# A change to a kernel

A Trainium2 kernel in Tile. Each change is traced through the code before it is run; then its result is given, and at the end why.

## The inputs

From the reference program:

~~~python
D_MODEL = 1024
BATCH = 1
SEQ = 512
DEPTH = 1
R_HEADS = 8
R_HEAD_DIM = 64
R_WIDTH = R_HEADS * R_HEAD_DIM
DECAY_LORA = 64
ICLR_LORA = 64
GATE_LORA = 160
LNX_EPS = 64e-5
R_COLS = 3 * R_WIDTH + DECAY_LORA + ICLR_LORA + GATE_LORA
N_Q_HEADS = 8
N_KV_HEADS = 2
GQA = N_Q_HEADS // N_KV_HEADS
HEAD_DIM = 64
N_WIDTH = N_Q_HEADS * HEAD_DIM
KV_WIDTH = N_KV_HEADS * HEAD_DIM
N_COLS = N_WIDTH + 6 * KV_WIDTH + 3 * N_Q_HEADS
CMP_BLOCK = 32
CMP_STRIDE = 16
CMP_HIDDEN = 256
SEL_BLOCK = 64
SEL_TOPK = 16
WINDOW = 512
Q_BLOCK = 128
ROPE_THETA = 500000.0
ROT_DIM = HEAD_DIM // 4
IN_COLS = R_COLS + N_COLS
MIX_WIDTH = R_WIDTH + N_WIDTH
D_FF = ((8 * D_MODEL + 3 * 256 - 1) // (3 * 256)) * 256
NORM_EPS = 1e-6
MASK = -1e30
FORCE = 1e6
kernel_name = "hymba_rwkv7_nsa_hybrid_layer"
~~~

The reference program's inputs, by name, type and shape:

~~~text
x: float32 [1, 512, 1024]
positions: int32 [1, 512]
norm_mix: float32 [1, 1024]
w_in: float32 [1, 1024, 3128]
mu_shift: float32 [1, 1824]
w0: float32 [1, 512]
w2: float32 [1, 64, 512]
a0: float32 [1, 512]
a2: float32 [1, 64, 512]
g2: float32 [1, 160, 512]
k_k: float32 [1, 512]
k_a: float32 [1, 512]
r_k: float32 [1, 8, 64]
lnx_w: float32 [1, 512]
lnx_b: float32 [1, 512]
pe_k: float32 [1, 32, 64]
wk1: float32 [1, 2048, 256]
bk1: float32 [1, 256]
wk2: float32 [1, 256, 64]
pe_v: float32 [1, 32, 64]
wv1: float32 [1, 2048, 256]
bv1: float32 [1, 256]
wv2: float32 [1, 256, 64]
w_out: float32 [1, 1024, 1024]
norm_ffn: float32 [1, 1024]
w_gate: float32 [1, 1024, 2816]
w_up: float32 [1, 1024, 2816]
w_down: float32 [1, 2816, 1024]
norm_final: float32 [1024]
~~~

## The kernel

This version passes the check below. Parts that the changes do not touch are left out, as marked.

~~~python
import math
from contextlib import ExitStack
import concourse.bass as bass
import concourse.tile as tile
from concourse import mybir
from concourse._compat import with_exitstack
F32 = mybir.dt.float32
F32R = mybir.dt.float32r
BF16 = mybir.dt.bfloat16
I32 = mybir.dt.int32
AF = mybir.ActivationFunctionType
OP = mybir.AluOpType
AX = mybir.AxisListType
PSUM = bass.MemoryType.PSUM
S, D = 512, 1024
NT, KB = S // 128, D // 128
RW, NW = 512, 512
RCOLS, INC = 1824, 3128
DFF = 2816
HD = 64
NCH = S // 64
EPS, LNX_EPS = 1e-6, 64e-5
MASK = -1e30
DECAY = math.exp(-0.5)
INV_FREQ = [1.0, 0.1939227432012558, 0.03760603070259094, 0.007292664609849453, 0.0014142135623842478,
            0.00027424818836152554, 5.3182957344688475e-05, 1.0313385246263351e-05]
TWO_PI = 6.283185
def turn_parts(n, bits=12):
    from fractions import Fraction
    pi = Fraction(314159265358979323846264338327950288419716939937510582097494459, 10 ** 62)
    rest, parts, unit = 1 / (2 * pi), [], Fraction(1, 2 ** 14)
    for _ in range(n):
        q = int(rest / unit)
        parts.append(float(q * unit))
        rest -= q * unit
        unit /= 2 ** bits
    return parts
@with_exitstack
def hybrid_layer(ctx: ExitStack, tc: tile.TileContext, x, positions, norm_mix, w_in, mu_shift, w0, w2, a0, a2,
                 g2, k_k, k_a, r_k, lnx_w, lnx_b, pe_k, wk1, bk1, wk2, pe_v, wv1, bv1, wv2, w_out, norm_ffn,
                 w_gate, w_up, w_down, norm_final, out):
    nc = tc.nc
    PE, DVE, ACT, POOL = nc.tensor, nc.vector, nc.scalar, nc.gpsimd
    sb = ctx.enter_context(tc.tile_pool(name="sb", bufs=1))
    pp = ctx.enter_context(tc.tile_pool(name="pp", bufs=1, space=PSUM))
    PS_BUFS = {"mm": 3, "s": 2, "pt": 2, "o": 1}
    def ps(tag, shape=(128, 512), dtype=F32):
        return pp.tile(list(shape), dtype, name="ps_" + tag, tag=tag, bufs=PS_BUFS[tag])
    SB_BUFS = {"L": 4, "b8": 6, "t4": 3, "t2": 5, "t2r": 1, "wraw": 2, "whi": 2, "wlo": 2}
    def st(shape, tag, bufs=1, dtype=F32):
        return sb.tile(list(shape), dtype, name=tag, tag=tag, bufs=SB_BUFS.get(tag, bufs))
    xf = x.rearrange("b s d -> (b s) d")
    of = out.rearrange("b s d -> (b s) d")
    w_in, w_out, w_gate, w_up, w_down = (w.rearrange("l a b -> (l a) b") for w in (w_in, w_out, w_gate, w_up, w_down))
    def bcast_row(v):
        return bass.AP(tensor=v.tensor, offset=v.offset, ap=[[0, 128], [1, D]])
    def load(src, n):
        b = src.shape[0] // 128
        raw = st([128, 2048], "wraw")[:, 0:b * n].rearrange("p (k n) -> p k n", n=n)
        nc.sync.dma_start(raw, src.rearrange("(k p) n -> p k n", p=128))
        return raw
    kvw = RCOLS + NW
    ident = st([128, 128], "ident")
    POOL.memset(ident, 1.0)
    POOL.affine_select(ident, ident, pattern=[[1, 128]], compare_op=OP.is_equal, fill=0.0, base=0, channel_multiplier=-1)
    eps_t = st([128, 2], "eps")
    POOL.memset(eps_t[:, 0:1], EPS)
    POOL.memset(eps_t[:, 1:2], LNX_EPS)
    xt = st([128, NT, D], "L")
    gain = st([128, D], "t4")
    nc.sync.dma_start(xt[:, 0], xf[0:128])
    nc.sync.dma_start(gain, bcast_row(norm_mix))
# ... lines 73 to 75 left out
    raw1 = load(w_in[:, 1536:1792], 256)
    def split(src, hi, lo):
        ACT.activation(hi, src, AF.Copy)
        DVE.tensor_sub(lo, src, hi.bitcast(F32))
    def parts(raw):
        b, n = raw.shape[1:]
        hi = st([128, 2048], "whi", 2, F32R)
        lo = st([128, 2048], "wlo", 2, F32R)
        v = [t[:, 0:b * n].rearrange("p (k n) -> p k n", n=n) for t in (hi, lo)]
        with tc.high_priority():
            for k in range(0, b, max(b // 2, 1)):
                e = k + max(b // 2, 1)
                split(raw[:, k:e], v[0][:, k:e], v[1][:, k:e])
        return v
    def weights(src, n):
        return parts(load(src, n))
    def mm3(o, lh, ll, rh, rl, start, stop):
        PE.matmul(o, lh, rh, start=start, stop=False)
        PE.matmul(o, lh, rl, start=False, stop=False)
        PE.matmul(o, ll, rh, start=False, stop=stop)
    def rstd_of(src, tag):
        junk = st([128, D], "t2", dtype=BF16)
        ss = st([128, 3], tag + "ss", 4)
        ACT.activation(junk, src, AF.Square, accum_out=ss[:, 0:1])
        ACT.activation(ss[:, 1:2], ss[:, 0:1], AF.Sqrt, scale=1.0 / D, bias=eps_t[:, 0:1])
        DVE.reciprocal(ss[:, 2:3], ss[:, 1:2])
        return ss[:, 2:3]
    def norm_transposed(src, gain, hT, lT):
        xn2 = st([128, 2, D], "b8")
        for t in range(NT):
# ... lines 106 to 125 left out
    rows, per, posf4 = scr[0:64, 0:128], scr[0:32, 128:256], scr[0:4, 256:384]
# ... lines 127 to 129 left out
    at = 0
# ... lines 131 to 154 left out
    POOL.affine_select(negb, negb, pattern=[[-1, 128]], compare_op=OP.is_ge, fill=MASK, base=0, channel_multiplier=1)
# ... lines 156 to 166 left out
    POOL.affine_select(cvalid, cvalid, pattern=[[128, NT], [-16, 32]], compare_op=OP.is_ge, fill=0.0, base=-31, channel_multiplier=1)
# ... lines 168 to 188 left out
    pt = ps("pt")
# ... lines 190 to 194 left out
    def col(name, i):
        return cs[:, row0[name] + i:row0[name] + i + 1]
# ... lines 197 to 209 left out
    invf = st([128, 8], "invf")
# ... lines 211 to 214 left out
    POOL.tensor_scalar(y_, ang, 4097.0, None, op0=OP.mult)
# ... lines 216 to 219 left out
    def mod(v, magic):
        POOL.tensor_scalar(z_, v, magic, None, op0=OP.add)
        POOL.tensor_scalar(t_, z_, -magic, None, op0=OP.add)
        POOL.tensor_sub(v, v, t_)
    ONE = 1.5 * 2.0 ** 23
# ... lines 225 to 233 left out
    POOL.tensor_scalar(cosf, acc, 0.25, None, op0=OP.add)
    mod(cosf, ONE)
    rope = st([128, 2, 5, 16], "rope")
# ... lines 237 to 244 left out
    def proj_tile(w, c0, m=128):
        p = ps("mm")
        for k in range(KB):
            mm3(p[0:m], w[0][:, k, c0:c0 + m], w[1][:, k, c0:c0 + m], xh[:, k], xl[:, k], k == 0, k == KB - 1)
        return p
    def proj_tok(w, t):
        n = w[0].shape[2]
        p = ps("mm")
        sl = slice(t * 128, (t + 1) * 128)
        for k in range(KB):
            mm3(p[:, 0:n], xh[:, k, sl], xl[:, k, sl], w[0][:, k], w[1][:, k], k == 0, k == KB - 1)
        return p[:, 0:n]
    def mix(p, j, o, m=128):
        tm = st([128, S + 1], "t2")
        POOL.memset(tm[0:m, 0:1], 0.0)
        ACT.activation(tm[0:m, 1:S + 1], p[0:m], AF.Copy, scale=cs[0:m, j:j + 1])
        DVE.scalar_tensor_tensor(o, p[0:m], omu[0:m, j:j + 1], tm[0:m, 0:S], op0=OP.mult, op1=OP.add)
    def rotate(o, src, tab, n, scale=1.0):
        m = src.shape[0]
        ACT.activation(o[:, :, 16:64], src[:, :, 16:64], AF.Copy, scale=scale)
        ta = st([128, 8, 16], "rot", 2)[0:m, 0:n]
        tb = st([128, 8, 16], "rot", 2)[0:m, 0:n]
        cosv, sinv = tab
        DVE.tensor_mul(ta, src[:, :, 0:16], cosv[:, None, :].to_broadcast([m, n, 16]))
        for a in (0, 8):
            DVE.tensor_mul(tb[:, :, a:a + 8], src[:, :, 8 - a:16 - a], sinv[:, None, a:a + 8].to_broadcast([m, n, 8]))
        POOL.tensor_add(o[:, :, 0:16], ta, tb)
    def ch(v):
        return v.rearrange("p (c t) -> p c t", t=64)
    T = {}
# ... lines 275 to 303 left out
        T.update(cum=sig, ah=ah, gl=gl)
    def job_tail(w):
# ... lines 306 to 310 left out
        gates = st([128, NT, 24], "gates")
        p = ps("pt")
# ... lines 313 to 315 left out
        T.update(gt=gt, gates=gates)
# ... lines 317 to 322 left out
        dend = st([128, 4, NCH], "dend")
        DVE.tensor_copy(dend, ep[:, :, :, 64])
        T.update(ep=ep, em=em, dend=dend)
    def head_rows(src, i, tag):
        p = ps(tag, (128, NT, 2))
        for t in range(NT):
            PE.matmul(p[:, t], src[:, t * 128:t * 128 + 128], ones2[:, 0:128:64], start=True, stop=True)
        return p
    def job_k(half):
        def f(w):
            if half == 0:
                T["rar"] = st([128, 4, 2, S], "L")
                T["tb"] = st([128, 2, 4, S], "L")
                T["rk"] = st([128, 4, S], "b8")
                T["rb"] = st([128, 4, S], "b8")
            ep, em, ah = T["ep"], T["em"], T["ah"]
            for j in range(2):
                i = half * 2 + j
                kx, sq, kn, tk = (T["tb"][:, i % 2, n] for n in range(4))
                mix(proj_tile(w, j * 128), 4 + i, kx)
                ACT.activation(sq, kx, AF.Square, scale=col("k_k", i))
                p = head_rows(sq, i, "s")
                rn = st([128, NT, 2], "rn", 2)
                DVE.tensor_scalar(rn, p, 1e-24, None, op0=OP.max)
                ACT.activation(rn, rn, AF.Sqrt)
                DVE.reciprocal(rn, rn)
                rx = sq.rearrange("p (t q d) -> p t q d", t=NT, q=2)
                ACT.activation(rx, rn[:, :, :, None].to_broadcast([128, NT, 2, 64]), AF.Copy)
                p = ps("s")
                for t in range(NT):
                    PE.transpose(p[:, t * 128:t * 128 + 128], rx[:, t].rearrange("p q d -> p (q d)"), ident)
                DVE.scalar_tensor_tensor(kn, kx, col("k_k", i), p, op0=OP.mult, op1=OP.mult)
                DVE.tensor_mul(ch(T["rar"][:, i, 0]), ch(kn), ep[:, i, :, 0:64])
                bt = sq
                DVE.scalar_tensor_tensor(bt, kn, -1.0, ah[:, i], op0=OP.mult, op1=OP.mult)
                DVE.tensor_mul(T["rb"][:, i], bt, em[:, i])
                POOL.tensor_scalar(tk, ah[:, i], col("k_a", i), oka[:, i:i + 1], op0=OP.mult, op1=OP.add)
                POOL.tensor_mul(tk, tk, kx)
                POOL.tensor_mul(T["rk"][:, i], tk, em[:, i])
        return f
    def job_r(half):
        def f(w):
            for j in range(2):
                i = half * 2 + j
                rx = st([128, S], "t2")
                mix(proj_tile(w, j * 128), i, rx)
                DVE.tensor_mul(ch(T["rar"][:, i, 1]), ch(rx), T["ep"][:, i, :, 1:65])
            if half == 1:
                solve()
        return f
    def solve():
        rar, rb = T["rar"], T["rb"]
        abc = st([128, NT, 8, 2, 64], "L")
        for t in range(NT):
            for par in range(2):
                p = ps("s", (128, 4, 128))
                q = slice(par * 64, par * 64 + 64)
                for i in range(4):
                    for c in range(2):
                        s0 = t * 128 + c * 64
                        PE.matmul(p[c * 64:c * 64 + 64, i], rb[q, i, s0:s0 + 64], rar[q, i, :, s0:s0 + 64], start=True, stop=True)
                DVE.tensor_mul(abc[:, t].rearrange("p (i q) a s -> p i q (a s)", q=2)[:, :, par], p,
                               amask.rearrange("p a s -> p (a s)")[:, None, :].to_broadcast([128, 4, 128]))
        blk = st([128, 32, 32], "t4")
        for q in range(4):
            nc.sync.dma_start(dblk[32 * q:32 * q + 32].rearrange("m s t -> s m t"),
                              abc[32 * q:32 * q + 32].rearrange("p t h a s -> p (t h) a s")[:, :, 0, 32 * (q % 2):32 * (q % 2) + 32])
        nc.sync.dma_start(blk, dblk)
        inv = st([128, 32, 32], "t4")
        POOL.memset(inv, 0.0)
        invd = inv.rearrange("p a b -> p (a b)")
        POOL.memset(bass.AP(tensor=invd.tensor, offset=invd.offset, ap=[list(invd.ap[0]), [33, 32]]), 1.0)
        tsol = st([128, 256], "t2")
        for s in range(31):
            n = 31 - s
            tv = tsol[:, 0:(s + 1) * n].rearrange("p (a b) -> p a b", b=n)
            DVE.tensor_mul(tv, inv[:, 0:s + 1, s:s + 1].to_broadcast([128, s + 1, n]),
                           blk[:, s:s + 1, s + 1:32].to_broadcast([128, s + 1, n]))
            DVE.tensor_add(inv[:, 0:s + 1, s + 1:32], inv[:, 0:s + 1, s + 1:32], tv)
        nc.sync.dma_start(dinv, inv)
        T["abc"] = abc
    def job_v(half):
        def f(w):
            if half == 0:
                T["rv"] = st([128, 4, S], "b8")
            for j in range(2):
                i = half * 2 + j
                mix(proj_tile(w, j * 128), 8 + i, T["rv"][:, i])
        return f
    def job_kv(b):
        def f(w):
            if b == 0:
                kvtok = st([128, 2, NT, 2, 2, 64], "b8")
                T["ktok"], T["vtok"] = kvtok[:, 0], kvtok[:, 1]
            for t in range(NT):
                p = proj_tok(w, t).rearrange("p (h d) -> p h d", d=64)
                for o, h0 in ((T["ktok"], 0), (T["vtok"], 2)):
                    rotate(o[:, t, b], p[:, h0:h0 + 2], (rope[:, 0, t], rope[:, 1, t]), 2)
        return f
    def job_q(half):
        def f(w):
            if half == 0:
                T["qtok"] = st([128, NT, 8, 64], "b8")
            for t in range(NT):
                p = proj_tok(w, t).rearrange("p (h d) -> p h d", d=64)
                rotate(T["qtok"][:, t, half * 4:half * 4 + 4], p, (ropeq[:, 0, t], ropeq[:, 1, t]), 4, 0.125)
        return f
    dr = ctx.enter_context(tc.tile_pool(name="dr", bufs=1, space=bass.MemoryType.DRAM))
    dblk = dr.tile([128, 32, 32], F32, name="dblk")
    dinv = dr.tile([128, 32, 32], F32, name="dinv")
    def cols(c0, n=256):
        return lambda: load(w_in[:, c0:c0 + n], n)
    def load_tail():
        raw = st([128, 2048], "wraw")[:, 0:448].rearrange("p (k n) -> p k n", n=56)
        nc.sync.dma_start(raw[:, :, 0:32], w_in[:, 1792:1824].rearrange("(k p) n -> p k n", p=128))
        nc.sync.dma_start(raw[:, :, 32:56], w_in[:, 3104:3128].rearrange("(k p) n -> p k n", p=128))
        return raw
    jobs = [(None, job_cmp), (None, job_lat), (load_tail, job_tail),
            (cols(512), job_k(0)), (cols(768), job_k(1)), (cols(0), job_r(0)), (cols(256), job_r(1)),
            (cols(1024), job_v(0)), (cols(1280), job_v(1)),
# ... lines 443 to 445 left out
    for n, (_, f) in enumerate(jobs):
        if n + 2 < len(jobs):
            raws.append(jobs[n + 2][0]())
        wn = parts(raws.pop(0)) if n + 1 < len(jobs) else None
        f(w)
        w = wn
    xk = T["xk"]
    hidT = st([128, 2, 2, 64], "hidT")
    for a, (w1, b1) in enumerate(((wk1, "bk1"), (wv1, "bv1"))):
        win = st([128, 16, 2, 32], "t4")
        POOL.memset(win[:, :, :, 31], 0.0)
        for j in range(16):
            DVE.tensor_scalar(win[:, j, :, 0:31], xk[:, a, :, j:j + 241:8], pet[:, a, j:j + 1], None, op0=OP.add)
        w1m = w1.rearrange("l a b -> (l a) b")
        ph = [ps("s"), ps("s")]
# ... lines 461 to 472 left out
    for u in range(2):
        PE.matmul(p[0:64, 0:64], hidT[:, 0, u], wc2[:, 0, u], start=u == 0, stop=u == 1)
    kct = st([64, 1, 64], "t2")
    rotate(kct, p[0:64, 0:64].rearrange("p (h d) -> p h d", h=1), (rope[0:64, 0, 4], rope[0:64, 1, 4]), 1)
    vcb = st([128, 2, 4, 64], "lora")
    POOL.memset(vcb, 0.0)
    for g in range(2):
        p = ps("s")
        rep = st([128, 2, 4, 32], "t2")
        ACT.activation(rep, hidT[:, 1, :, None, g * 32:g * 32 + 32].to_broadcast([128, 2, 4, 32]), AF.Copy)
        for u in range(2):
            PE.matmul(p[:, 0:64], rep[:, u].rearrange("p a n -> p (a n)"), wc2[:, 1, u], start=u == 0, stop=u == 1)
        for h in range(4):
            DVE.tensor_copy(vcb[h * 32:h * 32 + 32, g, h], p[h * 32:h * 32 + 32, 0:64])
    rar, abc, rb, rk_, rv, dend, gl, gt = (T[n] for n in ("rar", "abc", "rb", "rk", "rv", "dend", "gl", "gt"))
    akd = st([128, 8, 2, 128], "whi")
    rbx = st([128, 2, 8, 128], "whi")
    ybz = st([128, 2, 8, 128], "wlo")
    ybd, az = ybz[:, 0], ybz[:, 1]
    P = az
    qt2 = st([128, 2048], "wlo")
    Q = qt2[:, 0:1024].rearrange("p (h n) -> p h n", h=8)
    tmpA, tmpB = (qt2[:, 1024 + 512 * i:1536 + 512 * i].rearrange("p (i s) -> p i s", i=4) for i in range(2))
    wuv = st([128, 2048], "wraw")
    WU = wuv[:, 0:1024].rearrange("p (h n) -> p h n", h=8)
    vt, bt = (wuv[:, 1024 + 512 * i:1536 + 512 * i].rearrange("p (h n) -> p h n", h=8) for i in range(2))
    krys = st([128, 4, 512], "wraw")
    kt = krys[:, 0].rearrange("p (h n) -> p h n", h=8)
    rh, yh, ys = (krys[:, i].rearrange("p (i s) -> p i s", i=4) for i in (1, 2, 3))
    mst = st([128, 2, 4, 64], "smask")
    for z in (akd, rbx, ybd):
        POOL.memset(z, 0.0)
    rbd, b12 = rbx[:, 0], rbx[:, 1]
    yr = st([128, 4, S], "b8")
    M = None
    for t in range(NT):
        tl = slice(t * 128, t * 128 + 128)
        for q in range(4):
            nc.sync.dma_start(ybd[32 * q:32 * q + 32, :, 32 * q:32 * q + 32],
                              dinv[32 * q + t * 8:32 * q + t * 8 + 8].rearrange("h r s -> r h s"))
        for c in range(2):
            cr = slice(c * 64, c * 64 + 64)
            ACT.activation(rbd[cr, :, cr], abc[cr, t, :, 1], AF.Copy)
            ACT.activation(b12[c * 64:c * 64 + 32, :, c * 64 + 32:c * 64 + 64], abc[c * 64:c * 64 + 32, t, :, 0, 32:64], AF.Copy)
        for par in range(2):
            p = ps("mm", (128, 4, 128))
            q = slice(par * 64, par * 64 + 64)
            for i in range(4):
                for c in range(2):
                    s0 = t * 128 + c * 64
                    PE.matmul(p[c * 64:c * 64 + 64, i], rk_[q, i, s0:s0 + 64], rar[q, i, :, s0:s0 + 64], start=True, stop=True)
            for c in range(2):
                cr = slice(c * 64, c * 64 + 64)
                DVE.tensor_mul(akd.rearrange("p (i q) a s -> p i q a s", q=2)[cr, :, par, :, cr], p[cr].rearrange("p i (a s) -> p i a s", a=2),
                               amask[cr, None].to_broadcast([64, 4, 2, 64]))
        dv = dend[:, :, 2 * t:2 * t + 2, None].to_broadcast([128, 4, 2, 64])
        def scaled(src, o):
            DVE.tensor_mul(o.rearrange("p i (c s) -> p i c s", c=2), src[:, :, tl].rearrange("p i (c s) -> p i c s", c=2), dv)
            return o
        for src, o in ((rar[:, :, 0, tl], az[:, :, 0:64]), (rv[:, :, tl], vt), (scaled(rb, tmpA), bt), (scaled(rk_, tmpB), kt)):
            p = ps("mm", (128, 4, 128))
            for i in range(4):
                PE.transpose(p[:, i], src[:, i], ident)
            pv = p.rearrange("p i (q d) -> p (i q) d", q=2)
            if o is vt:
                vs = st([128, 8], "vs", 2)
                DVE.tensor_reduce(vs, pv, axis=AX.X, op=OP.add)
                DVE.scalar_tensor_tensor(o, vs[:, :, None].to_broadcast([128, 8, 64]), -1.0 / 64, pv, op0=OP.mult, op1=OP.add)
            else:
                ACT.activation(o, pv, AF.Copy)
        p = ps("mm", (128, 8, 64))
        for h in range(8):
            PE.matmul(p[:, h], akd[:, h, 0], vt[:, h], start=True, stop=True)
        ACT.activation(az[:, :, 64:128], p, AF.Copy)
        for l, r, o in ((ybd, az, Q), (b12, Q, P), (ybd, P, WU)):
            for h0 in (0, 4):
                p = ps("mm", (128, 4, 128))
                for h in range(4):
                    PE.matmul(p[:, h], l[:, h0 + h], r[:, h0 + h], start=True, stop=True)
                if o is WU:
                    DVE.tensor_add(o[:, h0:h0 + 4], p, Q[:, h0:h0 + 4])
                else:
                    ACT.activation(o[:, h0:h0 + 4], p, AF.Copy)
        p = ps("mm", (128, 4, 128))
        for h in range(8):
            i, q = h // 2, slice((h % 2) * 64, (h % 2) * 64 + 64)
            PE.matmul(p[q, i], WU[:, h, 0:64], rbd[:, h], start=True, stop=True)
        DVE.tensor_add(rh, p, rar[:, :, 1, tl])
        p = ps("mm", (128, 4, 128))
        for h in range(8):
            i, q = h // 2, slice((h % 2) * 64, (h % 2) * 64 + 64)
            PE.matmul(p[q, i], vt[:, h], akd[:, h, 1], start=True, stop=False)
            PE.matmul(p[q, i], WU[:, h, 64:128], rbd[:, h], start=False, stop=True)
        ACT.activation(yh, p, AF.Copy)
        for c in range(2):
            cg = 2 * t + c
            cr = slice(c * 64, c * 64 + 64)
            p = ps("mm", (128, 2, 4, 64))
            for h in range(8):
                i, q = h // 2, slice((h % 2) * 64, (h % 2) * 64 + 64)
                PE.matmul(p[q, 0, i], WU[cr, h, 0:64], bt[cr, h], start=True, stop=True)
                PE.matmul(p[q, 1, i], bt[cr, h], WU[cr, h, 64:128], start=True, stop=False)
                PE.matmul(p[q, 1, i], kt[cr, h], vt[cr, h], start=False, stop=True)
            pg = st([128, 2, 4, 64], "t2r", 1)
            phi, gam = pg[:, 0], (pg[:, 1] if M is not None else mst[:, 0])
            POOL.tensor_mul(phi, ident2[:, None, :].to_broadcast([128, 4, 64]), dend[:, :, cg:cg + 1].to_broadcast([128, 4, 64]))
            DVE.tensor_add(phi, phi, p[:, 0])
            ACT.activation(gam, p[:, 1], AF.Copy)
            if M is not None:
                for par in range(2):
                    q = slice(par * 64, par * 64 + 64)
                    py = ps("mm", (128, 4, 64))
                    for i in range(4):
                        PE.matmul(py[q, i], M[q, i], rh[q, i, cr], start=True, stop=True)
                    DVE.tensor_add(ys[q, :, cr], py[q], yh[q, :, cr])
                Mn = mst[:, cg % 2]
                for par in range(2):
                    q = slice(par * 64, par * 64 + 64)
                    pm = ps("mm", (128, 4, 64))
                    for i in range(4):
                        PE.matmul(pm[q, i], phi[q, i], M[q, i], start=True, stop=True)
                    DVE.tensor_add(Mn[q], pm[q], gam[q])
                M = Mn
            else:
                DVE.tensor_copy(ys[:, :, cr], yh[:, :, cr])
                M = gam
        ACT.activation(tmpA, ys, AF.Square)
        p = ps("mm", (128, 4, 2))
        for i in range(4):
            PE.matmul(p[:, i], tmpA[:, i], ones2[:, 0:128:64], start=True, stop=True)
        rn = st([128, NT, 2], "rn", 2)
        ACT.activation(rn, p, AF.Sqrt, scale=1.0 / 64, bias=eps_t[:, 1:2])
        DVE.reciprocal(rn, rn)
        p = ps("mm", (128, 4, 128))
        ACT.activation(tmpA.rearrange("p i (q d) -> p i q d", q=2), rn[:, :, :, None].to_broadcast([128, NT, 2, 64]), AF.Copy)
        for i in range(4):
            PE.transpose(p[:, i], tmpA[:, i], ident)
        yc = yr[:, :, tl]
        DVE.tensor_mul(yc, ys, p)
        for i in range(4):
            DVE.scalar_tensor_tensor(tmpB[:, i], rar[:, i, 1, tl], col("r_k", i), rk_[:, i, tl], op0=OP.mult, op1=OP.mult)
        p = ps("mm", (128, 4, 128))
        PE.matmul(p, ones2, tmpB, start=True, stop=True)
        DVE.tensor_mul(tmpB, p, rv[:, :, tl])
        def cb(name):
            return cs[:, row0[name]:row0[name] + 4, None].to_broadcast([128, 4, 128])
        DVE.tensor_mul(yc, yc, cb("lnx_w"))
        POOL.tensor_add(tmpB, tmpB, cb("lnx_b"))
        DVE.tensor_add(yc, yc, tmpB)
        p = ps("mm", (128, 4, 128))
        for i in range(4):
            PE.matmul(p[:, i], g2a[:, i * 128:i * 128 + 128], gl[:, tl], start=True, stop=False)
            PE.matmul(p[:, i], g2b[:, i * 128:i * 128 + 128], gt[0:32, tl], start=False, stop=True)
        DVE.tensor_mul(yc, yc, p)
    qtok, ktok, vtok, gates = (T[n] for n in ("qtok", "ktok", "vtok", "gates"))
    qT = st([128, 8, S], "L", dtype=F32R)
    kA = st([128, 2, 2, 2, S], "L", dtype=F32R)
    kcA = st([128, 2, 64], "kcA", dtype=F32R)
    kc2 = st([64, 4, 64], "t2", dtype=F32R)
    for a in range(2):
        ACT.activation(kc2[:, a], kct[:, 0], AF.Copy)
    for a in range(2):
        DVE.tensor_sub(kc2[:, 2 + a], kct[:, 0], kc2[:, 0].bitcast(F32))
    p = ps("s")
    for a in range(2):
        PE.transpose(p[:, a * 64:a * 64 + 64], kc2[:, 2 * a:2 * a + 2].rearrange("p a d -> p (a d)").bitcast(F32), ident[0:64, 0:64])
    ACT.activation(kcA, p[:, 0:128].rearrange("p (a n) -> p a n", a=2), AF.Copy)
    for t in range(NT):
        q2 = st([128, 8, 2, 64], "t4", 1, F32R)
        qs = qtok[:, t]
        ACT.activation(q2[:, :, 0], qs, AF.Copy)
        DVE.tensor_sub(q2[:, :, 1], qs, q2[:, :, 0].bitcast(F32))
        for h0 in (0, 4):
            p = ps("s", (128, 4, 128))
            for h in range(4):
                PE.transpose(p[:, h], q2[:, h0 + h].rearrange("p a d -> p (a d)").bitcast(F32), ident)
            ACT.activation(qT[:, h0:h0 + 4, t * 128:t * 128 + 128], p, AF.Copy)
        k2 = st([128, 4, 4, 64], "t4", 1, F32R)
        ks = ktok[:, t].rearrange("p b g d -> p (b g) d")
        for a in range(2):
            ACT.activation(k2[:, :, a], ks, AF.Copy)
        for a in range(2):
            DVE.tensor_sub(k2[:, :, 2 + a], ks, k2[:, :, 0].bitcast(F32))
        for a in range(2):
            p = ps("s", (128, 4, 128))
            for h in range(4):
                PE.transpose(p[:, h], k2[:, h, 2 * a:2 * a + 2].rearrange("p a d -> p (a d)").bitcast(F32), ident)
            ACT.activation(kA[:, :, :, a, t * 128:t * 128 + 128].rearrange("p b g s -> p (b g) s"), p, AF.Copy)
    yn = st([128, 4, S], "b8")
    for t in range(NT):
        n = (t + 1) * 128
        ql = slice(t * 128, t * 128 + 128)
        gv = gates[:, t].rearrange("p (h b) -> p b h", b=3)
        yt = st([128, 8, 64], "t2")
        for b in range(3):
            den = st([128, 8], "den", 2)
            po = ps("o", (128, 8, 64))
            if b == 0:
                pc = ps("s", (128, 8, 32))
                for h in range(8):
                    g = h // 4
                    for a in range(2):
                        PE.matmul(pc[:, h], qT[:, h, ql], kcA[:, a, g * 32:g * 32 + 32], start=a == 0, stop=a == 1)
                sc = st([128, 8, 32], "t2")
                mx = st([128, 8], "mx", 2)
                DVE.tensor_add(sc, pc, cneg[:, t, None, :].to_broadcast([128, 8, 32]))
                DVE.tensor_reduce(mx, sc, axis=AX.X, op=OP.max)
                DVE.tensor_sub(sc, sc, mx[:, :, None].to_broadcast([128, 8, 32]))
                ACT.activation(sc, sc, AF.Exp)
                DVE.tensor_reduce(den, sc, axis=AX.X, op=OP.add)
                POOL.tensor_mul(sc, sc, cvalid[:, t, None, :].to_broadcast([128, 8, 32]))
                p = ps("pt", (128, 2, 128))
                for g in range(2):
                    PE.transpose(p[:, g], sc[:, g * 4:g * 4 + 4].rearrange("p h n -> p (h n)"), ident)
                pcT = st([128, 2, 128], "t2")
                ACT.activation(pcT, p, AF.Copy)
                for g in range(2):
                    PE.matmul(po[:, g * 4:g * 4 + 4], pcT[:, g], vcb[:, g].rearrange("p h d -> p (h d)"), start=True, stop=True)
            else:
                for h in range(8):
                    g = h // 4
                    pS = ps("s")
                    for a in range(2):
                        PE.matmul(pS[:, 0:n], qT[:, h, ql], kA[:, b - 1, g, a, 0:n], start=a == 0, stop=False)
                    PE.matmul(pS[:, t * 128:n], identb, negb, start=False, stop=True)
                    m = st([128, 1], "m", 8)
                    DVE.tensor_reduce(m, pS[:, 0:n], axis=AX.X, op=OP.max, negate=True)
                    prt = st([128, 2, S], "t4")
                    pr, pTs = prt[:, 0], prt[:, 1]
                    ACT.activation(pr[:, 0:n], pS[:, 0:n], AF.Exp, bias=m, accum_out=den[:, h:h + 1])
                    pT = ps("pt")
                    for j in range(t + 1):
                        PE.transpose(pT[:, j * 128:j * 128 + 128], pr[:, j * 128:j * 128 + 128], ident)
                    if h % 2:
                        DVE.tensor_copy(pTs[:, 0:n], pT[:, 0:n])
                    else:
                        ACT.activation(pTs[:, 0:n], pT[:, 0:n], AF.Copy)
                    for j in range(t + 1):
                        PE.matmul(po[:, h], pTs[:, j * 128:j * 128 + 128], vtok[:, j, b - 1, g], start=j == 0, stop=j == t)
            coef = st([128, 8], "coef", 2)
            DVE.reciprocal(coef, den)
            DVE.tensor_mul(coef, coef, gv[:, b])
            cv = coef[:, :, None].to_broadcast([128, 8, 64])
            if b == 0:
                DVE.tensor_mul(yt, po, cv)
            else:
                y2 = st([128, 8, 64], "t2")
                DVE.tensor_mul(y2, po, cv)
                POOL.tensor_add(yt, yt, y2)
        p = ps("pt", (128, 4, 128))
        for k in range(4):
            PE.transpose(p[:, k], yt[:, 2 * k:2 * k + 2].rearrange("p h d -> p (h d)"), ident)
        ACT.activation(yn[:, :, ql], p, AF.Copy)
    x2 = st([128, NT, D], "L")
    nc.sync.dma_start(x2, xf.rearrange("(t p) d -> p t d", p=128))
    gain2 = st([128, D], "t4")
    nc.sync.dma_start(gain2, bcast_row(norm_ffn))
    ORDER = ["s", "s", "pt", "pt", "o", "mm", "mm", "mm"]
    def accumulate(hi, lo, w, blocks):
        banks = [ps(o) for o in ORDER]
        for k0 in range(0, blocks, 2):
            wh, wl = weights(w[k0 * 128:k0 * 128 + 256], D)
            for t in range(NT):
                for f in range(2):
                    for k in range(2):
                        a, b = hi(k0 + k, t), lo(k0 + k, t)
                        mm3(banks[t * 2 + f], a, b, wh[:, k, f * 512:f * 512 + 512], wl[:, k, f * 512:f * 512 + 512],
                            k0 + k == 0, k0 + k == blocks - 1)
        return banks
    def jit(src):
        done = {}
        def part(j):
            def f(k, t):
                if k not in done:
                    done[k] = (st([128, S], "t2", dtype=F32R), st([128, S], "t2", dtype=F32R))
                    split(src(k), *done[k])
                return done[k][j][:, t * 128:t * 128 + 128]
            return f
        return part(0), part(1)
    banks = accumulate(*jit(lambda k: (yr if k < 4 else yn)[:, k % 4]), w_out, 8)
    for t in range(NT):
        for f in range(2):
            sl = slice(f * 512, f * 512 + 512)
            DVE.tensor_add(x2[:, t, sl], banks[t * 2 + f], x2[:, t, sl])
    fh = st([128, KB, S], "L", dtype=F32R)
    fl = st([128, KB, S], "L", dtype=F32R)
    for _ in norm_transposed(lambda t: x2[:, t], gain2, fh, fl):
        pass
    NF = DFF // 128
    hid = []
    for f in range(0, NF, 4):
        h4 = st([128, 4, S], "b8")
        hid += [h4[:, i] for i in range(4)]
    for f0 in range(0, NF, 2):
        pg = []
        gw = weights(w_gate[:, f0 * 128:f0 * 128 + 256], 256)
        uw = weights(w_up[:, f0 * 128:f0 * 128 + 256], 256)
        for j in range(2):
            pr_ = []
            for (wh, wl), tag in ((gw, "mm"), (uw, "o")):
                p = ps(tag)
                for k in range(KB):
                    mm3(p, wh[:, k, j * 128:j * 128 + 128], wl[:, k, j * 128:j * 128 + 128], fh[:, k], fl[:, k], k == 0, k == KB - 1)
                pr_.append(p)
            sg = st([128, S], "t2")
            ACT.activation(sg, pr_[0], AF.Silu)
            DVE.tensor_mul(hid[f0 + j], sg, pr_[1])
    banks = accumulate(*jit(lambda k: hid[k]), w_down, NF)
    gain3 = st([128, D], "t4")
    nc.sync.dma_start(gain3, bcast_row(norm_final))
    o2 = st([128, 2, D], "b8")
    for t in range(NT):
        for f in range(2):
            sl = slice(f * 512, f * 512 + 512)
            DVE.tensor_add(x2[:, t, sl], banks[t * 2 + f], x2[:, t, sl])
        r = rstd_of(x2[:, t], "f")
# ... lines 789 to 791 left out
_INS = ['x', 'positions', 'norm_mix', 'w_in', 'mu_shift', 'w0', 'w2', 'a0', 'a2', 'g2', 'k_k', 'k_a', 'r_k', 'lnx_w',
        'lnx_b', 'pe_k', 'wk1', 'bk1', 'wk2', 'pe_v', 'wv1', 'bv1', 'wv2', 'w_out', 'norm_ffn', 'w_gate', 'w_up',
        'w_down', 'norm_final']
def kernel(**inputs):
# ... lines 796 to 802 left out
    for name in _INS:
        a = _np.ascontiguousarray(inputs[name])
        arrays[f"in_{name}_dram"] = a
        args.append(nc.dram_tensor(f"in_{name}_dram", a.shape, _mybir.dt.from_np(a.dtype), kind="ExternalInput").ap())
    args.append(nc.dram_tensor("out_0_dram", (1, S, D), F32, kind="ExternalOutput").ap())
# ... lines 808 to 812 left out
~~~

## The check

Each version is built for the chip and then run in the instruction-level simulator with its race detector on. The run must end, and the outputs must be finite and agree with the reference within bounds. A version can fail by a data race, a semaphore race, a deadlock, NaN or inf, wrong values, a read of memory that it has not written, or a refusal by the build. The simulator fills memory that was never written with NaN and refuses most reads of bytes that still belong to an earlier tile. Tile gives a tile its slot at its first write; tiles of one tag take their slots in the order in which the code first writes them, while other ready work may be reordered; a deadlock over slots is found when the kernel is built. The race detector takes semaphore waits and drains, with what follows from them, as order. Queue order serves between TensorE's matmuls and transposes, except in the row-tile case below; on another engine it does not order a compute instruction's write after an earlier compute instruction's read, whatever the distance. It also counts as data races, when nothing orders them, two engines on one PSUM bank and 32-partition quadrant, reads included; two matmuls from different row tiles of one tiling mode into one bank and quadrant; and two Pool instructions in which different Q7 cores both read or both write the same 16 partitions, the cores being counted from each operand's start partition. A wait on an engine's compute instruction covers its earlier compute instructions. Most reads of SBUF or PSUM bytes last written under another tensor's name are refused, padding included.

## Change 1, to the kernel above

~~~diff
--- before.py
+++ after.py
@@ -43,10 +43,10 @@
     PE, DVE, ACT, POOL = nc.tensor, nc.vector, nc.scalar, nc.gpsimd
     sb = ctx.enter_context(tc.tile_pool(name="sb", bufs=1))
     pp = ctx.enter_context(tc.tile_pool(name="pp", bufs=1, space=PSUM))
-    PS_BUFS = {"mm": 3, "s": 2, "pt": 2, "o": 1}
+    PS_BUFS = {"mm": 3, "b": 1, "s": 2, "pt": 1, "o": 1}
     def ps(tag, shape=(128, 512), dtype=F32):
         return pp.tile(list(shape), dtype, name="ps_" + tag, tag=tag, bufs=PS_BUFS[tag])
-    SB_BUFS = {"L": 4, "b8": 6, "t4": 3, "t2": 5, "t2r": 1, "wraw": 2, "whi": 2, "wlo": 2}
+    SB_BUFS = {"L": 4, "b8": 6, "t4": 3, "t2": 3, "wraw": 2, "whi": 2, "wlo": 2}
     def st(shape, tag, bufs=1, dtype=F32):
         return sb.tile(list(shape), dtype, name=tag, tag=tag, bufs=SB_BUFS.get(tag, bufs))
     xf = x.rearrange("b s d -> (b s) d")
@@ -400,6 +400,8 @@
                            blk[:, s:s + 1, s + 1:32].to_broadcast([128, s + 1, n]))
             DVE.tensor_add(inv[:, 0:s + 1, s + 1:32], inv[:, 0:s + 1, s + 1:32], tv)
         nc.sync.dma_start(dinv, inv)
+        for i in range(4):
+            POOL.tensor_mul(ch(rb[:, i]), ch(rb[:, i]), T["dend"][:, i, :, None].to_broadcast([128, NCH, 64]))
         T["abc"] = abc
     def job_v(half):
         def f(w):
@@ -412,12 +414,26 @@
     def job_kv(b):
         def f(w):
             if b == 0:
-                kvtok = st([128, 2, NT, 2, 2, 64], "b8")
-                T["ktok"], T["vtok"] = kvtok[:, 0], kvtok[:, 1]
+                T["kA"] = st([128, 2, 2, S], "b8", dtype=F32R)
+                T["kB"] = st([128, 2, S], "kB", dtype=F32R)
+                vp = st([128, 2, 1024], "b8")
+                T["vtok"] = vp[:, 0].rearrange("p (t b g d) -> p t b g d", t=NT, b=2, g=2)
+                T["pg"] = vp[:, 1].rearrange("p (c a i d) -> p c a i d", c=2, a=2, i=4)
             for t in range(NT):
+                tl = slice(t * 128, t * 128 + 128)
                 p = proj_tok(w, t).rearrange("p (h d) -> p h d", d=64)
-                for o, h0 in ((T["ktok"], 0), (T["vtok"], 2)):
-                    rotate(o[:, t, b], p[:, h0:h0 + 2], (rope[:, 0, t], rope[:, 1, t]), 2)
+                kt = st([128, 2, 64], "kt", 2)
+                for o, h0 in ((kt, 0), (T["vtok"][:, t, b], 2)):
+                    rotate(o, p[:, h0:h0 + 2], (rope[:, 0, t], rope[:, 1, t]), 2)
+                k2 = st([128, 3, 2, 64], "t2", dtype=F32R)
+                for a in range(2):
+                    ACT.activation(k2[:, 0:2, a], kt, AF.Copy)
+                DVE.tensor_sub(k2[:, 2], kt, k2[:, 0:2, 0].bitcast(F32))
+                p = ps("s", (128, 4, 128))
+                for h in range(3):
+                    PE.transpose(p[:, h], k2[:, h].rearrange("p a d -> p (a d)").bitcast(F32), ident)
+                ACT.activation(T["kA"][:, b, :, tl], p[:, 0:2], AF.Copy)
+                ACT.activation(T["kB"][:, b, tl], p[:, 2], AF.Copy)
         return f
     def job_q(half):
         def f(w):
@@ -492,20 +508,23 @@
     P = az
     qt2 = st([128, 2048], "wlo")
     Q = qt2[:, 0:1024].rearrange("p (h n) -> p h n", h=8)
-    tmpA, tmpB = (qt2[:, 1024 + 512 * i:1536 + 512 * i].rearrange("p (i s) -> p i s", i=4) for i in range(2))
+    sk, rh0 = (qt2[:, 1024 + 512 * i:1536 + 512 * i].rearrange("p (i s) -> p i s", i=4) for i in range(2))
     wuv = st([128, 2048], "wraw")
     WU = wuv[:, 0:1024].rearrange("p (h n) -> p h n", h=8)
     vt, bt = (wuv[:, 1024 + 512 * i:1536 + 512 * i].rearrange("p (h n) -> p h n", h=8) for i in range(2))
     krys = st([128, 4, 512], "wraw")
     kt = krys[:, 0].rearrange("p (h n) -> p h n", h=8)
-    rh, yh, ys = (krys[:, i].rearrange("p (i s) -> p i s", i=4) for i in (1, 2, 3))
+    tmpA, tmpB, rh1 = (krys[:, i].rearrange("p (i s) -> p i s", i=4) for i in (1, 2, 3))
+    rhs = rh0, rh1
     mst = st([128, 2, 4, 64], "smask")
     for z in (akd, rbx, ybd):
         POOL.memset(z, 0.0)
     rbd, b12 = rbx[:, 0], rbx[:, 1]
-    yr = st([128, 4, S], "b8")
-    M = None
-    for t in range(NT):
+    yrn = st([128, 2, 4, S], "L")
+    yr, yn = yrn[:, 0], yrn[:, 1]
+    pgt = [[[T["pg"][:, c, a] for c in range(2)] for a in range(2)],
+           [[yn[:, :, 256 + a * 128 + c * 64:320 + a * 128 + c * 64] for c in range(2)] for a in range(2)]]
+    def stage_a(t):
         tl = slice(t * 128, t * 128 + 128)
         for q in range(4):
             nc.sync.dma_start(ybd[32 * q:32 * q + 32, :, 32 * q:32 * q + 32],
@@ -526,10 +545,8 @@
                 DVE.tensor_mul(akd.rearrange("p (i q) a s -> p i q a s", q=2)[cr, :, par, :, cr], p[cr].rearrange("p i (a s) -> p i a s", a=2),
                                amask[cr, None].to_broadcast([64, 4, 2, 64]))
         dv = dend[:, :, 2 * t:2 * t + 2, None].to_broadcast([128, 4, 2, 64])
-        def scaled(src, o):
-            DVE.tensor_mul(o.rearrange("p i (c s) -> p i c s", c=2), src[:, :, tl].rearrange("p i (c s) -> p i c s", c=2), dv)
-            return o
-        for src, o in ((rar[:, :, 0, tl], az[:, :, 0:64]), (rv[:, :, tl], vt), (scaled(rb, tmpA), bt), (scaled(rk_, tmpB), kt)):
+        DVE.tensor_mul(sk.rearrange("p i (c s) -> p i c s", c=2), rk_[:, :, tl].rearrange("p i (c s) -> p i c s", c=2), dv)
+        for src, o in ((rar[:, :, 0, tl], az[:, :, 0:64]), (rv[:, :, tl], vt), (rb[:, :, tl], bt), (sk, kt)):
             p = ps("mm", (128, 4, 128))
             for i in range(4):
                 PE.transpose(p[:, i], src[:, i], ident)
@@ -557,13 +574,15 @@
         for h in range(8):
             i, q = h // 2, slice((h % 2) * 64, (h % 2) * 64 + 64)
             PE.matmul(p[q, i], WU[:, h, 0:64], rbd[:, h], start=True, stop=True)
+        rh = rhs[t % 2]
         DVE.tensor_add(rh, p, rar[:, :, 1, tl])
         p = ps("mm", (128, 4, 128))
         for h in range(8):
             i, q = h // 2, slice((h % 2) * 64, (h % 2) * 64 + 64)
             PE.matmul(p[q, i], vt[:, h], akd[:, h, 1], start=True, stop=False)
             PE.matmul(p[q, i], WU[:, h, 64:128], rbd[:, h], start=False, stop=True)
-        ACT.activation(yh, p, AF.Copy)
+        ACT.activation(yr[:, :, tl], p, AF.Copy)
+        pgs = pgt[t % 2]
         for c in range(2):
             cg = 2 * t + c
             cr = slice(c * 64, c * 64 + 64)
@@ -573,45 +592,52 @@
                 PE.matmul(p[q, 0, i], WU[cr, h, 0:64], bt[cr, h], start=True, stop=True)
                 PE.matmul(p[q, 1, i], bt[cr, h], WU[cr, h, 64:128], start=True, stop=False)
                 PE.matmul(p[q, 1, i], kt[cr, h], vt[cr, h], start=False, stop=True)
-            pg = st([128, 2, 4, 64], "t2r", 1)
-            phi, gam = pg[:, 0], (pg[:, 1] if M is not None else mst[:, 0])
+            phi, gam = pgs[0][c], pgs[1][c]
             POOL.tensor_mul(phi, ident2[:, None, :].to_broadcast([128, 4, 64]), dend[:, :, cg:cg + 1].to_broadcast([128, 4, 64]))
             DVE.tensor_add(phi, phi, p[:, 0])
             ACT.activation(gam, p[:, 1], AF.Copy)
-            if M is not None:
-                for par in range(2):
-                    q = slice(par * 64, par * 64 + 64)
-                    py = ps("mm", (128, 4, 64))
-                    for i in range(4):
-                        PE.matmul(py[q, i], M[q, i], rh[q, i, cr], start=True, stop=True)
-                    DVE.tensor_add(ys[q, :, cr], py[q], yh[q, :, cr])
-                Mn = mst[:, cg % 2]
-                for par in range(2):
-                    q = slice(par * 64, par * 64 + 64)
-                    pm = ps("mm", (128, 4, 64))
-                    for i in range(4):
-                        PE.matmul(pm[q, i], phi[q, i], M[q, i], start=True, stop=True)
-                    DVE.tensor_add(Mn[q], pm[q], gam[q])
-                M = Mn
-            else:
-                DVE.tensor_copy(ys[:, :, cr], yh[:, :, cr])
-                M = gam
+        return rh, pgs
+    def stage_b(t, rh, pgs, M):
+        tl = slice(t * 128, t * 128 + 128)
+        ys = yr[:, :, tl]
+        for c in range(2):
+            cg = 2 * t + c
+            cr = slice(c * 64, c * 64 + 64)
+            phi, gam = pgs[0][c], pgs[1][c]
+            if M is None:
+                M = mst[:, 0]
+                ACT.activation(M, gam, AF.Copy)
+                continue
+            Mn = mst[:, cg % 2]
+            for par in range(2):
+                q = slice(par * 64, par * 64 + 64)
+                pm = ps("b", (128, 4, 64))
+                for i in range(4):
+                    PE.matmul(pm[q, i], phi[q, i], M[q, i], start=True, stop=True)
+                DVE.tensor_add(Mn[q], pm[q], gam[q])
+            for par in range(2):
+                q = slice(par * 64, par * 64 + 64)
+                py = ps("b", (128, 4, 64))
+                for i in range(4):
+                    PE.matmul(py[q, i], M[q, i], rh[q, i, cr], start=True, stop=True)
+                DVE.tensor_add(ys[q, :, cr], py[q], ys[q, :, cr])
+            M = Mn
         ACT.activation(tmpA, ys, AF.Square)
-        p = ps("mm", (128, 4, 2))
+        p = ps("b", (128, 4, 2))
         for i in range(4):
             PE.matmul(p[:, i], tmpA[:, i], ones2[:, 0:128:64], start=True, stop=True)
         rn = st([128, NT, 2], "rn", 2)
         ACT.activation(rn, p, AF.Sqrt, scale=1.0 / 64, bias=eps_t[:, 1:2])
         DVE.reciprocal(rn, rn)
-        p = ps("mm", (128, 4, 128))
+        p = ps("b", (128, 4, 128))
         ACT.activation(tmpA.rearrange("p i (q d) -> p i q d", q=2), rn[:, :, :, None].to_broadcast([128, NT, 2, 64]), AF.Copy)
         for i in range(4):
             PE.transpose(p[:, i], tmpA[:, i], ident)
-        yc = yr[:, :, tl]
+        yc = ys
         DVE.tensor_mul(yc, ys, p)
         for i in range(4):
             DVE.scalar_tensor_tensor(tmpB[:, i], rar[:, i, 1, tl], col("r_k", i), rk_[:, i, tl], op0=OP.mult, op1=OP.mult)
-        p = ps("mm", (128, 4, 128))
+        p = ps("b", (128, 4, 128))
         PE.matmul(p, ones2, tmpB, start=True, stop=True)
         DVE.tensor_mul(tmpB, p, rv[:, :, tl])
         def cb(name):
@@ -619,14 +645,22 @@
         DVE.tensor_mul(yc, yc, cb("lnx_w"))
         POOL.tensor_add(tmpB, tmpB, cb("lnx_b"))
         DVE.tensor_add(yc, yc, tmpB)
-        p = ps("mm", (128, 4, 128))
+        p = ps("b", (128, 4, 128))
         for i in range(4):
             PE.matmul(p[:, i], g2a[:, i * 128:i * 128 + 128], gl[:, tl], start=True, stop=False)
             PE.matmul(p[:, i], g2b[:, i * 128:i * 128 + 128], gt[0:32, tl], start=False, stop=True)
         DVE.tensor_mul(yc, yc, p)
-    qtok, ktok, vtok, gates = (T[n] for n in ("qtok", "ktok", "vtok", "gates"))
+        return M
+    M = None
+    prev = None
+    for t in range(NT):
+        cur = stage_a(t)
+        if prev is not None:
+            M = stage_b(t - 1, *prev, M)
+        prev = cur
+    stage_b(NT - 1, *prev, M)
+    qtok, vtok, gates, kA, kB = (T[n] for n in ("qtok", "vtok", "gates", "kA", "kB"))
     qT = st([128, 8, S], "L", dtype=F32R)
-    kA = st([128, 2, 2, 2, S], "L", dtype=F32R)
     kcA = st([128, 2, 64], "kcA", dtype=F32R)
     kc2 = st([64, 4, 64], "t2", dtype=F32R)
     for a in range(2):
@@ -636,29 +670,23 @@
     p = ps("s")
     for a in range(2):
         PE.transpose(p[:, a * 64:a * 64 + 64], kc2[:, 2 * a:2 * a + 2].rearrange("p a d -> p (a d)").bitcast(F32), ident[0:64, 0:64])
-    ACT.activation(kcA, p[:, 0:128].rearrange("p (a n) -> p a n", a=2), AF.Copy)
+    kcA0 = st([128, 64], "invf")
+    POOL.memset(kcA0, 0.0)
+    ACT.activation(kcA[:, 0], p[:, 0:64], AF.Copy)
+    DVE.tensor_copy(kcA[:, 1], kcA0)
+    for g in range(2):
+        gs = slice(g * 64, g * 64 + 64)
+        ACT.activation(kcA[gs, 1, g * 32:g * 32 + 32], p[gs, 64 + g * 32:96 + g * 32], AF.Copy)
     for t in range(NT):
         q2 = st([128, 8, 2, 64], "t4", 1, F32R)
-        qs = qtok[:, t]
-        ACT.activation(q2[:, :, 0], qs, AF.Copy)
-        DVE.tensor_sub(q2[:, :, 1], qs, q2[:, :, 0].bitcast(F32))
-        for h0 in (0, 4):
+        for g in range(2):
+            hs = slice(g * 4, g * 4 + 4)
+            ACT.activation(q2[:, hs, g], qtok[:, t, hs], AF.Copy)
+            DVE.tensor_sub(q2[:, hs, 1 - g], qtok[:, t, hs], q2[:, hs, g].bitcast(F32))
             p = ps("s", (128, 4, 128))
             for h in range(4):
-                PE.transpose(p[:, h], q2[:, h0 + h].rearrange("p a d -> p (a d)").bitcast(F32), ident)
-            ACT.activation(qT[:, h0:h0 + 4, t * 128:t * 128 + 128], p, AF.Copy)
-        k2 = st([128, 4, 4, 64], "t4", 1, F32R)
-        ks = ktok[:, t].rearrange("p b g d -> p (b g) d")
-        for a in range(2):
-            ACT.activation(k2[:, :, a], ks, AF.Copy)
-        for a in range(2):
-            DVE.tensor_sub(k2[:, :, 2 + a], ks, k2[:, :, 0].bitcast(F32))
-        for a in range(2):
-            p = ps("s", (128, 4, 128))
-            for h in range(4):
-                PE.transpose(p[:, h], k2[:, h, 2 * a:2 * a + 2].rearrange("p a d -> p (a d)").bitcast(F32), ident)
-            ACT.activation(kA[:, :, :, a, t * 128:t * 128 + 128].rearrange("p b g s -> p (b g) s"), p, AF.Copy)
-    yn = st([128, 4, S], "b8")
+                PE.transpose(p[:, h], q2[:, g * 4 + h].rearrange("p a d -> p (a d)").bitcast(F32), ident)
+            ACT.activation(qT[:, hs, t * 128:t * 128 + 128], p, AF.Copy)
     for t in range(NT):
         n = (t + 1) * 128
         ql = slice(t * 128, t * 128 + 128)
@@ -692,8 +720,9 @@
                 for h in range(8):
                     g = h // 4
                     pS = ps("s")
-                    for a in range(2):
-                        PE.matmul(pS[:, 0:n], qT[:, h, ql], kA[:, b - 1, g, a, 0:n], start=a == 0, stop=False)
+                    gs = slice(g * 64, g * 64 + 64)
+                    PE.matmul(pS[:, 0:n], qT[:, h, ql], kA[:, b - 1, g, 0:n], start=True, stop=False)
+                    PE.matmul(pS[:, 0:n], qT[gs, h, ql], kB[gs, b - 1, 0:n], start=False, stop=False)
                     PE.matmul(pS[:, t * 128:n], identb, negb, start=False, stop=True)
                     m = st([128, 1], "m", 8)
                     DVE.tensor_reduce(m, pS[:, 0:n], axis=AX.X, op=OP.max, negate=True)
@@ -727,7 +756,7 @@
     nc.sync.dma_start(x2, xf.rearrange("(t p) d -> p t d", p=128))
     gain2 = st([128, D], "t4")
     nc.sync.dma_start(gain2, bcast_row(norm_ffn))
-    ORDER = ["s", "s", "pt", "pt", "o", "mm", "mm", "mm"]
+    ORDER = ["s", "s", "pt", "o", "b", "mm", "mm", "mm"]
     def accumulate(hi, lo, w, blocks):
         banks = [ps(o) for o in ORDER]
         for k0 in range(0, blocks, 2):
@@ -740,13 +769,14 @@
                             k0 + k == 0, k0 + k == blocks - 1)
         return banks
     def jit(src):
+        ring = st([128, 4, 2, S], "L", dtype=F32R)
         done = {}
         def part(j):
             def f(k, t):
                 if k not in done:
-                    done[k] = (st([128, S], "t2", dtype=F32R), st([128, S], "t2", dtype=F32R))
-                    split(src(k), *done[k])
-                return done[k][j][:, t * 128:t * 128 + 128]
+                    done[k] = ring[:, k % 4]
+                    split(src(k), done[k][:, 0], done[k][:, 1])
+                return done[k][:, j, t * 128:t * 128 + 128]
             return f
         return part(0), part(1)
     banks = accumulate(*jit(lambda k: (yr if k < 4 else yn)[:, k % 4]), w_out, 8)
~~~

### Trace

1. Hunks in order.
- PS_BUFS: new tag "b" (1), "pt" 2→1. SB_BUFS: "t2" 5→3, "t2r" gone.
- solve: in-place Pool scaling of `rb` by `dend`.
- job_kv: `kA`, `vp` ("b8"), `kB` (new tag), `kt` (2 slots), `k2` ("t2"), transposes into "s".
- Views `sk`, `rh0`, `tmpA`, `tmpB`, `rh1` remapped.
- `yrn` ("L") holds `yr`, `yn`; `pgt` in `vp[:, 1]` and in `yn`.
- stage_a/stage_b split, "b" bank, pipelined loop.
- `kcA0` (tag "invf"), masked `kcA[:, 1]`; `q2` halves swapped for g=1; old `k2` block removed.
- Score matmuls use `kA`, `kB`.
- ORDER changed; `jit` uses an "L" `ring`.

The bodies of job_cmp, job_lat, job_tail, norm_transposed and the job list's end are partly left out and are not guessed at.

2. PSUM count: 3+1+2+1+1 = 8 banks. ORDER takes s,s,pt,o,b,mm,mm,mm, each within its count. With "pt" at one slot, `pT` is copied to `pTs` before the next `pT` is written, and that copy needs no later "pt" tile.

3. SBUF per partition: "t2" is sized by `[128, S+1]`, 2052 B padded to about 2080 B; two slots less and "t2r" (2048 B) save about 6.2 KB. Added: `kB` 4096 B, `kt` 2×512 B, "invf" 32→256 B: 5344 B. `kA`, `vp` are 8 KiB, `yrn`, `ring` 16 KiB, fitting their tags. The total falls.

4. `rb` scaling. The `abc` matmuls read `rb` first; Tile orders the Pool write after them. `ch(rb[:, i])` is [128,8,64]; `dend[:, i, :, None]` broadcasts to the same. The only later reader is the `bt` transpose, which formerly took `scaled(rb)`. All operands start at partition 0 in SBUF, legal for Pool.

5. job_kv layout. `k2[:, 0:2, a]` = `kt` for a=0,1, so row h holds head h hi twice. `k2[:, 2]` = `kt` − hi, shape [128,2,64], head 0 lo then head 1 lo. After transposing, `kA[:, b, g]` = [hi_g; hi_g], `kB[:, b]` = [lo_0; lo_1]. `q2` for g=0 is [hi; lo], for g=1 [lo; hi]. The first matmul gives hi·hi + lo·hi; `qT[gs]` is q hi in both cases (partitions 0:64 for g=0, 64:128 for g=1), against lo_g. Only lo·lo is dropped, second order. `kcA[gs, 1, g*32:...]` copies lo of head g's columns onto the q-hi rows, zeros elsewhere from `kcA0`; every element is written before the `pc` matmuls.

6. Row tiles. The K=64 matmul lies between two K=128 matmuls on `pS`; these differ in tiling mode. Two K=64 matmuls from different row tiles into one bank: only the "s" ring carries h=3 (row 0) to h=5 (row 64) in the same slot, and there the new tile waits for the release after Exp. In stage_b each `pm`, `py` is its own "b" tile writing a separate quadrant pair.

7. stage_a/stage_b values. Trip t=0 uses `rh0`, `pgt[0]`; t=1 uses `rh1`, `pgt[1]`; stage_b(0) is traced before stage_a(2) rewrites set 0. `pgt[1]` occupies `yn` columns 256..511, rewritten by attention only after stage_b(3). `tmpA`, `tmpB` no longer alias anything stage_a writes. M: cg=0 copies to `mst[:, 0]`; cg=1 writes `mst[:, 1]` reading slot 0; cg=2 writes slot 0 while `py` reads the old M in slot 1. `ys` is filled by stage_a, so the removed copy is covered.

8. "L" slots, 4. During the recurrence: `rar`, `abc`, `yrn`; `xh`/`xl` are allocated in unseen lines, but their printed readers are the jobs. Later: `yrn`, `qT`, `x2`, `ring` = 4. Then `fh`, `fl`: `qT`, `ring`, `yrn` are released after the w_out accumulate, which needs neither. The last `ring` follows `fh`, `fl`, `x2`. In `ring`, k0=4 rewrites slot 0 after the k=0 matmuls in trace order. No cycle.

9. "b8" slots, 6. Live through the recurrence: `rk`, `rb`, `rv`, `kA`, `vp`, `qtok` = 6, as many as the old `rk`, `rb`, `rv`, `kvtok`, `qtok`, `yr`. The difference: `kA` and `vp` are claimed during the jobs, where the old `yr` came after them. Does an earlier "b8" tile survive? `em` is last read in job_k, `ah` too, `ep` in job_r. `xk` is read by the `win` loop after all jobs; its tag is unseen. If it is "b8", the sixth tile waits on the `win` DVE reads, which need "t4" slots and `pet`; the verdict cannot rest on that.

10. "t2" slots, now 3. `kct` is written by `rotate(kct, ...)` and last read for `kc2`, after the recurrence. Sequence: `kct`, `rep`, `rep` (short-lived), `kc2`, then per t: `yt`, `sc`, `pcT`, `y2`, `y2`. `kc2` takes a released `rep` slot; `kct` is released after its last read for `kc2`, and `kc2` after the `kcA` transposes. In attention: `yt` is first written by `DVE.tensor_mul(yt, po, cv)`, after `sc` and `pcT`; at most `sc`, `pcT`, `yt` are live, and `sc` frees after its transposes. `y2` then has room. `gt`, `gl` are read in stage_b; `vcb` reuses "lora" before the recurrence, and their tags are unseen. During jobs: job_r holds `rx` and `tm` = 2; `tsol` spans the 31 steps, with `tm` of job_v beside it = 2. If `gt` holds one more, job_r reaches 3, `kct`+`gt`+`rep` reaches 3, and `kc2` follows freely. The printed lines fit.

11. "invf" slot, 1. `kcA0` waits for the release of `invf`, used in the rope setup. The Pool memset is placed after that release. `DVE.tensor_copy(kcA[:, 1], kcA0)` writes float32r from fp32, as `split` does on DVE with `lo`.

12. Name check. `kt` inside job_kv is local to `f`; the outer `kt` view is assigned later and is unaffected. "rot" with 2 slots serves `ta`, `tb` per call. `T["pg"]` exists before `pgt` is built. `vp[:, 1]` is fully written by `phi`, `gam` before reads: `POOL.tensor_mul(phi, ...)` covers [128,4,64]. For `pgt[1]` the view is strided by 512, all partitions from 0.

13. The accumulation in `pS`: `start=True` covers [0:n] on all quadrants; the K=64 matmul has M=128 and adds on set bits; the mask matmul adds last. The float32r operands at base partition 64 match between `qT[gs]` and `kB[gs]`, as the tile-position rule of the Trainium skill, "TensorE: Matmul & The Clock Gate", requires.

14. Weighing. No printed line yields a certain fault. The riskiest new access is the K=64 matmul into `pS`, closed by the shared `gs` start partition and by the "s" release between heads. The remaining risk is slot pressure: "b8" full at six during the jobs and "t2" at three, which would appear as a build-time deadlock if unseen tiles hold a slot; a builder refusal of the float32r half-height matmul ranks next. On the printed lines the forecast is a pass.

Verdict before the run: it passes the check (chance of passing: 52 in 100).

### Result

The version passed the check.

## Why change 1 passed

A near version failed with a data race:

~~~text
PsumBankConflict: PSUM bank conflict (core 0): PE WRITE(ps_s_3300) and the earlier PE WRITE(ps_s_3300) both use PSUM bank 0, partitions 0-31, and nothing orders them: the earlier instruction is PE instruction #1781 and engine PE is only synchronized with PE instructions through #1709. PSUM collision: two Tensor Engine matmuls from different row tiles (stationary operands at SBUF partitions 0 and 64, tiling mode 64x128) write the same PSUM bank quadrant (partitions 0-127 and 0-127) without ordering. The PE array runs different row tiles of one tiling mode concurrently; on trn2 this is NRT error 1004 (PSUM_COLLISION) at 4 or more fp32 columns per matmul and silently wrong sums at 1-2 columns.
[cut]
~~~

From that version to this one:

~~~diff
--- before.py
+++ after.py
@@ -671,5 +671,11 @@
     for a in range(2):
         PE.transpose(p[:, a * 64:a * 64 + 64], kc2[:, 2 * a:2 * a + 2].rearrange("p a d -> p (a d)").bitcast(F32), ident[0:64, 0:64])
-    ACT.activation(kcA, p[:, 0:128].rearrange("p (a n) -> p a n", a=2), AF.Copy)
+    kcA0 = st([128, 64], "invf")
+    POOL.memset(kcA0, 0.0)
+    ACT.activation(kcA[:, 0], p[:, 0:64], AF.Copy)
+    DVE.tensor_copy(kcA[:, 1], kcA0)
+    for g in range(2):
+        gs = slice(g * 64, g * 64 + 64)
+        ACT.activation(kcA[gs, 1, g * 32:g * 32 + 32], p[gs, 64 + g * 32:96 + g * 32], AF.Copy)
     for t in range(NT):
         q2 = st([128, 8, 2, 64], "t4", 1, F32R)
@@ -694,7 +700,6 @@
                 for h in range(8):
                     g = h // 4
-                    gs = slice(g * 64, g * 64 + 64)
-                    PE.matmul(pc[:, h], qT[:, h, ql], kcA[:, 0, g * 32:g * 32 + 32], start=True, stop=False)
-                    PE.matmul(pc[:, h], qT[gs, h, ql], kcA[gs, 1, g * 32:g * 32 + 32], start=False, stop=True)
+                    for a in range(2):
+                        PE.matmul(pc[:, h], qT[:, h, ql], kcA[:, a, g * 32:g * 32 + 32], start=a == 0, stop=a == 1)
                 sc = st([128, 8, 32], "t2")
                 mx = st([128, 8], "mx", 2)
~~~

The weakest place is the compressed-score tile `pc = ps("s", (128, 8, 32))`. All eight heads write it, 8×32×4 = 1024 B, inside one bank on partitions 0-127.

The near version used `PE.matmul(pc[:, h], qT[gs, h, ql], kcA[gs, 1, ...])`. That puts the stationary operand at partition 0 for h=0..3 and at 64 for h=4..7. The message reports this pattern: one `ps_s` tile, row tiles 0 and 64, mode 64x128, unordered. It names no heads; the pair is likely one of each group in `pc`.

The rule is that queue order does not separate matmuls from different row tiles of one tiling mode writing one bank and quadrant. The message states it, and the Trainium skill, "PSUM — Partial Sum Buffer", agrees: error 1004 from 4 fp32 columns, and these write 32.

The passing version keeps both `pc` matmuls full height with `qT[:, h, ql]`. It selects the q-hi half by data: `DVE.tensor_copy(kcA[:, 1], kcA0)` zeroes the operand, and `kcA[gs, 1, g * 32:g * 32 + 32]` receives the lo part on the q-hi rows only. The mask follows `q2`, which swaps its halves for g=1, and keeps lo·lo out as the half-height form did; an unmasked [lo; lo] read at full height would also be correct and would only add lo·lo.

The half-height form remains on `pS`. There `pS = ps("s")` gives each head its own tile, so a reused bank waits for the earlier tile's release. Behaviour on the chip was not run.

The trace in hindsight. Steps 5 and 6 decided it, but neither named `pc` as the bank that the full-height `kcA` matmuls protect; step 14 ranked `pS` riskiest.

Step 6, "only the "s" ring carries h=3 (row 0) to h=5 (row 64)", is false. With two alternating slots, h=2 to h=4 also crosses row tiles, as do h=6, 7 to h=0, 1 of the next branch; releases order these too. "A separate quadrant pair" is false: four `pm`/`py` tiles cover two pairs.

Steps 8 to 11 rested on left-out tags and uses, step 6 on the unprinted `identb`, step 3 on no larger "t2" tile in the left-out lines. The pass settles the "b8" and "t2" deadlock doubts and the build's acceptance of the half-height float32r matmul.

To carry over. When a change introduces half-height matmuls whose start partition depends on a head or group index, list every PSUM tile those matmuls write and check that no tile's bank and quadrant receives both row tiles. A tile per head or a full-height matmul against a zero-masked operand avoids the collision.
